# Loading the last four weight units of the second output projection into the raw staging slots

A Trainium2 kernel in raw Bass, reviewed for correctness before it was run.

## The reference

~~~python
import jax, jax.numpy as jnp
from jax import lax
import numpy as np
D_MODEL = 2048
BATCH = 1
SEQ = 512
DEPTH = 1
Q_BLOCK = 128
HEAD_WIDTH = 128
MLA_HEADS = (D_MODEL // 2) // HEAD_WIDTH
MLA_NOPE_DIM = 128
MLA_ROPE_DIM = 64
MLA_V_DIM = 128
MLA_QK_DIM = MLA_NOPE_DIM + MLA_ROPE_DIM
MLA_Q_RANK = 768
MLA_KV_RANK = 512
MLA_WIDTH = MLA_HEADS * MLA_V_DIM
FOX_HEADS = (D_MODEL // 2) // HEAD_WIDTH
FOX_HEAD_DIM = HEAD_WIDTH
FOX_WIDTH = FOX_HEADS * FOX_HEAD_DIM
D_MIX = MLA_WIDTH + FOX_WIDTH
ROPE_THETA = 10000.0
NORM_EPS = 1e-6
IN_SPLITS = (MLA_Q_RANK, MLA_KV_RANK, MLA_ROPE_DIM, MLA_WIDTH,
             FOX_WIDTH, FOX_WIDTH, FOX_WIDTH, FOX_HEADS, FOX_WIDTH)
D_IN = (MLA_Q_RANK + MLA_KV_RANK + MLA_ROPE_DIM + MLA_WIDTH
        + 4 * FOX_WIDTH + FOX_HEADS)
def _rms_norm(x, g):
    xf = x.astype(jnp.float32)
    y = xf * lax.rsqrt(jnp.mean(xf * xf, axis=-1, keepdims=True) + NORM_EPS)
    return (y * g.astype(jnp.float32)).astype(x.dtype)
def _rope_angles(positions, dim):
    inv_freq = ROPE_THETA ** (-jnp.arange(0, dim, 2, dtype=jnp.float32) / dim)
    ang = positions.astype(jnp.float32)[..., None] * inv_freq
    return jnp.cos(ang), jnp.sin(ang)
def _apply_rope(x, cos, sin):
    xf = x.astype(jnp.float32)
    half = xf.shape[-1] // 2
    x1, x2 = xf[..., :half], xf[..., half:]
    out = jnp.concatenate([x1 * cos - x2 * sin, x2 * cos + x1 * sin], axis=-1)
    return out.astype(x.dtype)
def _causal_block_sweep(score_fn, v):
    b, seq = v.shape[0], v.shape[1]
    n_blocks = seq // Q_BLOCK
    key_pos = jnp.arange(seq)
    def one_block(i):
        start = i * Q_BLOCK
        logits = score_fn(start)
        q_pos = start + jnp.arange(Q_BLOCK)
        logits = jnp.where(key_pos[None, :] <= q_pos[:, None], logits, -jnp.inf)
        p = jax.nn.softmax(logits, axis=-1).astype(v.dtype)
        return jnp.einsum('bhqs,bshd->bqhd', p, v)
    out = lax.map(one_block, jnp.arange(n_blocks))
    return out.transpose(1, 0, 2, 3, 4).reshape(b, seq, -1)
def _mla_branch(q_lat, kv_lat, k_rope_raw, g_q, w_uq, g_kv, w_ukv, cos, sin):
    b, s, _ = q_lat.shape
    q = (_rms_norm(q_lat, g_q) @ w_uq).reshape(b, s, MLA_HEADS, MLA_QK_DIM)
    q_nope = q[..., :MLA_NOPE_DIM]
    q_rope = _apply_rope(q[..., MLA_NOPE_DIM:], cos[:, :, None, :], sin[:, :, None, :])
    kv = (_rms_norm(kv_lat, g_kv) @ w_ukv).reshape(b, s, MLA_HEADS, MLA_NOPE_DIM + MLA_V_DIM)
    k_nope, v = kv[..., :MLA_NOPE_DIM], kv[..., MLA_NOPE_DIM:]
    k_rope = _apply_rope(k_rope_raw, cos, sin)
    scale = MLA_QK_DIM ** -0.5
    def score(start):
        qn = lax.dynamic_slice_in_dim(q_nope, start, Q_BLOCK, axis=1)
        qr = lax.dynamic_slice_in_dim(q_rope, start, Q_BLOCK, axis=1)
        s_nope = jnp.einsum('bqhd,bshd->bhqs', qn, k_nope, preferred_element_type=jnp.float32)
        s_rope = jnp.einsum('bqhr,bsr->bhqs', qr, k_rope, preferred_element_type=jnp.float32)
        return (s_nope + s_rope) * scale
    return _causal_block_sweep(score, v)
def _fox_branch(q, k, v, f_logit, b_forget):
    b, s, _ = q.shape
    q = q.reshape(b, s, FOX_HEADS, FOX_HEAD_DIM)
    k = k.reshape(b, s, FOX_HEADS, FOX_HEAD_DIM)
    v = v.reshape(b, s, FOX_HEADS, FOX_HEAD_DIM)
    log_f = jax.nn.log_sigmoid(f_logit.astype(jnp.float32) + b_forget.astype(jnp.float32))
    c = jnp.cumsum(log_f, axis=1).transpose(0, 2, 1)
    scale = FOX_HEAD_DIM ** -0.5
    def score(start):
        qb = lax.dynamic_slice_in_dim(q, start, Q_BLOCK, axis=1)
        cq = lax.dynamic_slice_in_dim(c, start, Q_BLOCK, axis=2)
        logits = jnp.einsum('bqhd,bshd->bhqs', qb, k, preferred_element_type=jnp.float32) * scale
        return logits + cq[:, :, :, None] - c[:, :, None, :]
    return _causal_block_sweep(score, v)
def _hybrid_layer(x, cos, sin, g_pre, w_in, g_q, w_uq, g_kv, w_ukv, b_forget, w_out, g_post):
    h = _rms_norm(x, g_pre)
    proj = h @ w_in
    split_points = np.cumsum(IN_SPLITS)[:-1].tolist()
    (q_lat, kv_lat, k_rope_raw, gate_mla,
     fq, fk, fv, f_logit, gate_fox) = jnp.split(proj, split_points, axis=-1)
    o_mla = _mla_branch(q_lat, kv_lat, k_rope_raw, g_q, w_uq, g_kv, w_ukv, cos, sin) * jax.nn.silu(gate_mla)
    o_fox = _fox_branch(fq, fk, fv, f_logit, b_forget) * jax.nn.silu(gate_fox)
    o = jnp.concatenate([o_mla, o_fox], axis=-1) @ w_out
    return x + _rms_norm(o, g_post)
def first_inputs(seed: int = 0) -> dict:
    key = jax.random.key(seed)
    ks = jax.random.split(key, 12)
    f32 = jnp.float32
    x = jax.random.normal(ks[0], (BATCH, SEQ, D_MODEL), f32)
    offsets = jax.random.randint(ks[1], (BATCH, 1), 0, 1024, dtype=jnp.int32)
    positions = jnp.arange(SEQ, dtype=jnp.int32)[None, :] + offsets
    g_pre = 1.0 + 0.02 * jax.random.normal(ks[2], (DEPTH, D_MODEL), f32)
    w_in = jax.random.normal(ks[3], (DEPTH, D_MODEL, D_IN), f32) * D_MODEL ** -0.5
    g_q_latent = 1.0 + 0.02 * jax.random.normal(ks[4], (DEPTH, MLA_Q_RANK), f32)
    w_uq = jax.random.normal(ks[5], (DEPTH, MLA_Q_RANK, MLA_HEADS * MLA_QK_DIM), f32) * MLA_Q_RANK ** -0.5
    g_kv_latent = 1.0 + 0.02 * jax.random.normal(ks[6], (DEPTH, MLA_KV_RANK), f32)
    w_ukv = jax.random.normal(ks[7], (DEPTH, MLA_KV_RANK, MLA_HEADS * (MLA_NOPE_DIM + MLA_V_DIM)), f32) * MLA_KV_RANK ** -0.5
    b_forget = 3.0 + 0.1 * jax.random.normal(ks[8], (DEPTH, FOX_HEADS), f32)
    w_out = jax.random.normal(ks[9], (DEPTH, D_MIX, D_MODEL), f32) * D_MIX ** -0.5
    g_post = 1.0 + 0.02 * jax.random.normal(ks[10], (DEPTH, D_MODEL), f32)
    return {"x": x, "positions": positions, "g_pre": g_pre, "w_in": w_in,
            "g_q_latent": g_q_latent, "w_uq": w_uq, "g_kv_latent": g_kv_latent,
            "w_ukv": w_ukv, "b_forget": b_forget, "w_out": w_out, "g_post": g_post}
def first_block(x, positions, g_pre, w_in, g_q_latent, w_uq, g_kv_latent, w_ukv, b_forget, w_out, g_post):
    cos, sin = _rope_angles(positions, MLA_ROPE_DIM)
    for l in range(DEPTH):
        x = _hybrid_layer(x, cos, sin, g_pre[l], w_in[l], g_q_latent[l], w_uq[l],
                          g_kv_latent[l], w_ukv[l], b_forget[l], w_out[l], g_post[l])
    return x
D_MIX_2 = D_MODEL
RMS_EPS = 1e-6
NEG_INF = -1e30
TINY = 1e-30
WIDTH_A = D_MIX_2 // 2
HEAD_DIM_A = 128
N_HEADS_A = WIDTH_A // HEAD_DIM_A
N_KV_A = 2
GROUP_A = N_HEADS_A // N_KV_A
KV_A = N_KV_A * HEAD_DIM_A
CMP_BLOCK = 32
CMP_STRIDE = 16
CMP_HIDDEN = 256
SEL_BLOCK = 64
SEL_TOPK = 16
SEL_Q_CHUNK = 32
WIN_A = 512
FORCE_SCORE = 1e4
WIDTH_B = D_MIX_2 - WIDTH_A
HEAD_DIM_B = 64
N_HEADS_B = WIDTH_B // HEAD_DIM_B
N_KV_B = 2
GROUP_B = N_HEADS_B // N_KV_B
KV_B = N_KV_B * HEAD_DIM_B
WIN_B = 128
IN_SIZES = (WIDTH_A, KV_A, KV_A, KV_A, KV_A, KV_A, KV_A, WIDTH_A, 3 * N_HEADS_A,
            WIDTH_B, KV_B, KV_B, WIDTH_B)
D_IN_2 = 2 * WIDTH_A + 6 * KV_A + 3 * N_HEADS_A + 2 * WIDTH_B + 2 * KV_B
def _rmsnorm(x, g):
    xf = x.astype(jnp.float32)
    y = xf * lax.rsqrt(jnp.mean(xf * xf, axis=-1, keepdims=True) + RMS_EPS)
    return (y * g.astype(jnp.float32)).astype(x.dtype)
def _heads(t, n, d):
    return t.reshape(t.shape[0], t.shape[1], n, d)
def _rope(x):
    S, d = x.shape[1], x.shape[-1]
    inv = ROPE_THETA ** (-jnp.arange(0, d, 2, dtype=jnp.float32) / d)
    ang = jnp.arange(S, dtype=jnp.float32)[:, None] * inv[None, :]
    cos = jnp.cos(ang)[None, :, None, :]
    sin = jnp.sin(ang)[None, :, None, :]
    xf = x.astype(jnp.float32)
    x1, x2 = xf[..., : d // 2], xf[..., d // 2:]
    return jnp.concatenate([x1 * cos - x2 * sin, x2 * cos + x1 * sin], axis=-1).astype(x.dtype)
def _masked_softmax(s, mask, sink=None):
    s = jnp.where(mask, s.astype(jnp.float32), NEG_INF)
    m = jnp.max(s, axis=-1, keepdims=True)
    if sink is not None:
        m = jnp.maximum(m, sink)
    e = jnp.where(mask, jnp.exp(s - m), 0.0)
    denom = jnp.sum(e, axis=-1, keepdims=True)
    if sink is not None:
        denom = denom + jnp.exp(sink - m)
    return e / jnp.maximum(denom, TINY)
def _compress(kv, pos_emb, w1, w2):
    B, S, Hkv, D = kv.shape
    n_c = (S - CMP_BLOCK) // CMP_STRIDE + 1
    idx = jnp.arange(n_c)[:, None] * CMP_STRIDE + jnp.arange(CMP_BLOCK)[None, :]
    blocks = kv[:, idx] + pos_emb[None, None, :, None, :].astype(kv.dtype)
    flat = blocks.transpose(0, 1, 3, 2, 4).reshape(B, n_c, Hkv, CMP_BLOCK * D)
    return jax.nn.silu(flat @ w1) @ w2
def _compressed_attention(q, kc, vc):
    S, D = q.shape[1], q.shape[-1]
    n_c = kc.shape[1]
    s = jnp.einsum('bskgd,bckd->bkgsc', q, kc) * (D ** -0.5)
    ends = jnp.arange(n_c) * CMP_STRIDE + CMP_BLOCK - 1
    mask = ends[None, :] <= jnp.arange(S)[:, None]
    p = _masked_softmax(s, mask)
    o = jnp.einsum('bkgsc,bckd->bskgd', p.astype(vc.dtype), vc)
    return o, p
def _select_blocks(p_cmp, S):
    n_c = p_cmp.shape[-1]
    n_sel = S // SEL_BLOCK
    c_start = np.arange(n_c) * CMP_STRIDE
    j_start = np.arange(n_sel) * SEL_BLOCK
    overlap = (c_start[:, None] < j_start[None, :] + SEL_BLOCK) & (c_start[:, None] + CMP_BLOCK > j_start[None, :])
    p_sel = jnp.einsum('bkgsc,cj->bksj', p_cmp, jnp.asarray(overlap, jnp.float32))
    t = jnp.arange(S)[:, None]
    j = jnp.arange(n_sel)[None, :]
    cur = t // SEL_BLOCK
    forced = (j == 0) | (j == cur) | (j == cur - 1)
    valid = j * SEL_BLOCK <= t
    score = jnp.where(forced, FORCE_SCORE, jnp.where(valid, p_sel, -1.0))
    _, idx = lax.top_k(score, min(SEL_TOPK, n_sel))
    return idx
def _selected_attention(q, k, v, idx):
    B, S, Hkv, G, D = q.shape
    K = idx.shape[-1]
    n_sel = S // SEL_BLOCK
    n_ch = S // SEL_Q_CHUNK
    kb = k.reshape(B, n_sel, SEL_BLOCK, Hkv, D).transpose(0, 3, 1, 2, 4)
    vb = v.reshape(B, n_sel, SEL_BLOCK, Hkv, D).transpose(0, 3, 1, 2, 4)
    gather = jax.vmap(jax.vmap(lambda blocks, i: blocks[i]))
    scale = D ** -0.5
    def chunk_fn(args):
        qc, ic, tc = args
        kg = gather(kb, ic)
        vg = gather(vb, ic)
        s = jnp.einsum('bckgd,bkcnld->bkgcnl', qc, kg) * scale
        tok = ic[..., None] * SEL_BLOCK + jnp.arange(SEL_BLOCK)
        mask = (tok <= tc[None, None, :, None, None])[:, :, None]
        C = qc.shape[1]
        p = _masked_softmax(s.reshape(B, Hkv, G, C, K * SEL_BLOCK), mask.reshape(B, Hkv, 1, C, K * SEL_BLOCK))
        p = p.reshape(B, Hkv, G, C, K, SEL_BLOCK)
        return jnp.einsum('bkgcnl,bkcnld->bckgd', p.astype(vg.dtype), vg)
    qs = jnp.moveaxis(q.reshape(B, n_ch, SEL_Q_CHUNK, Hkv, G, D), 1, 0)
    ids = jnp.moveaxis(idx.reshape(B, Hkv, n_ch, SEL_Q_CHUNK, K), 2, 0)
    ts = jnp.arange(S).reshape(n_ch, SEL_Q_CHUNK)
    o = lax.map(chunk_fn, (qs, ids, ts))
    return jnp.moveaxis(o, 0, 1).reshape(B, S, Hkv, G, D)
def _banded_attention(q, k, v, window, sink=None):
    B, S, Hkv, G, D = q.shape
    nq = S // Q_BLOCK
    kv_len = window + Q_BLOCK
    pad = ((0, 0), (window, 0), (0, 0), (0, 0))
    idx = jnp.arange(nq)[:, None] * Q_BLOCK + jnp.arange(kv_len)[None, :]
    kb = jnp.pad(k, pad)[:, idx]
    vb = jnp.pad(v, pad)[:, idx]
    qb = q.reshape(B, nq, Q_BLOCK, Hkv, G, D)
    s = jnp.einsum('bnqkgd,bnjkd->bnkgqj', qb, kb) * (D ** -0.5)
    key_pos = idx - window
    q_pos = jnp.arange(S).reshape(nq, Q_BLOCK)
    diff = q_pos[:, :, None] - key_pos[:, None, :]
    mask = ((diff >= 0) & (diff < window) & (key_pos[:, None, :] >= 0))[None, :, None, None]
    sink_b = None if sink is None else sink.astype(jnp.float32)[None, None, :, :, None, None]
    p = _masked_softmax(s, mask, sink_b)
    o = jnp.einsum('bnkgqj,bnjkd->bnqkgd', p.astype(vb.dtype), vb)
    return o.reshape(B, S, Hkv, G, D)
def second_inputs(seed: int = 0) -> dict:
    key = jax.random.key(seed)
    ks = jax.random.split(key, 12)
    def nrm(k, shape, scale):
        return jax.random.normal(k, shape, jnp.float32) * scale
    flat_in = CMP_BLOCK * HEAD_DIM_A
    return {
        'x': nrm(ks[0], (BATCH, SEQ, D_MODEL), 1.0),
        'w_in': nrm(ks[1], (DEPTH, D_MODEL, D_IN_2), D_MODEL ** -0.5),
        'cmp_k_w1': nrm(ks[2], (DEPTH, flat_in, CMP_HIDDEN), flat_in ** -0.5),
        'cmp_k_w2': nrm(ks[3], (DEPTH, CMP_HIDDEN, HEAD_DIM_A), CMP_HIDDEN ** -0.5),
        'cmp_v_w1': nrm(ks[4], (DEPTH, flat_in, CMP_HIDDEN), flat_in ** -0.5),
        'cmp_v_w2': nrm(ks[5], (DEPTH, CMP_HIDDEN, HEAD_DIM_A), CMP_HIDDEN ** -0.5),
        'cmp_k_pos': nrm(ks[6], (DEPTH, CMP_BLOCK, HEAD_DIM_A), 0.1),
        'cmp_v_pos': nrm(ks[7], (DEPTH, CMP_BLOCK, HEAD_DIM_A), 0.1),
        'sinks': nrm(ks[8], (DEPTH, N_HEADS_B), 1.0),
        'w_out': nrm(ks[9], (DEPTH, D_MIX_2, D_MODEL), D_MIX_2 ** -0.5),
        'norm_g': 1.0 + nrm(ks[10], (DEPTH, D_MODEL), 0.01),
        'final_g': 1.0 + nrm(ks[11], (D_MODEL,), 0.01),
    }
def second_block(x, w_in, cmp_k_w1, cmp_k_w2, cmp_v_w1, cmp_v_w2, cmp_k_pos, cmp_v_pos, sinks, w_out, norm_g, final_g):
    B, S, _ = x.shape
    offsets = np.cumsum(IN_SIZES)[:-1].tolist()
    for l in range(DEPTH):
        h = _rmsnorm(x, norm_g[l])
        proj = h @ w_in[l]
        (qa, kca, vca, ksa, vsa, kwa, vwa, za, ga,
         qb, kb, vb, zb) = jnp.split(proj, offsets, axis=-1)
        qa = _rope(_heads(qa, N_HEADS_A, HEAD_DIM_A)).reshape(B, S, N_KV_A, GROUP_A, HEAD_DIM_A)
        kc = _compress(_rope(_heads(kca, N_KV_A, HEAD_DIM_A)), cmp_k_pos[l], cmp_k_w1[l], cmp_k_w2[l])
        vc = _compress(_heads(vca, N_KV_A, HEAD_DIM_A), cmp_v_pos[l], cmp_v_w1[l], cmp_v_w2[l])
        o_cmp, p_cmp = _compressed_attention(qa, kc, vc)
        sel_idx = _select_blocks(p_cmp, S)
        o_sel = _selected_attention(qa, _rope(_heads(ksa, N_KV_A, HEAD_DIM_A)), _heads(vsa, N_KV_A, HEAD_DIM_A), sel_idx)
        o_win = _banded_attention(qa, _rope(_heads(kwa, N_KV_A, HEAD_DIM_A)), _heads(vwa, N_KV_A, HEAD_DIM_A), WIN_A)
        gates = jax.nn.sigmoid(ga.astype(jnp.float32)).reshape(B, S, N_KV_A, GROUP_A, 3).astype(x.dtype)
        o_a = gates[..., 0:1] * o_cmp + gates[..., 1:2] * o_sel + gates[..., 2:3] * o_win
        y_a = o_a.reshape(B, S, WIDTH_A) * jax.nn.silu(za)
        qb = _rope(_heads(qb, N_HEADS_B, HEAD_DIM_B)).reshape(B, S, N_KV_B, GROUP_B, HEAD_DIM_B)
        o_b = _banded_attention(qb, _rope(_heads(kb, N_KV_B, HEAD_DIM_B)), _heads(vb, N_KV_B, HEAD_DIM_B),
                                WIN_B, sink=sinks[l].reshape(N_KV_B, GROUP_B))
        y_b = o_b.reshape(B, S, WIDTH_B) * jax.nn.silu(zb)
        x = x + jnp.concatenate([y_a, y_b], axis=-1) @ w_out[l]
    return _rmsnorm(x, final_g)
def setup_inputs(seed=0):
    out = dict(first_inputs(seed))
    for name, value in second_inputs(seed + 1).items():
        if name != "x":
            out[name + "_2"] = value
    return out
def reference(
    x, positions, g_pre, w_in, g_q_latent, w_uq, g_kv_latent, w_ukv, b_forget, w_out, g_post,
    w_in_2, cmp_k_w1_2, cmp_k_w2_2, cmp_v_w1_2, cmp_v_w2_2, cmp_k_pos_2, cmp_v_pos_2, sinks_2,
    w_out_2, norm_g_2, final_g_2,
):
    x = first_block(
        x, positions, g_pre, w_in, g_q_latent, w_uq, g_kv_latent, w_ukv, b_forget, w_out,
        g_post,
    )
    return second_block(
        x, w_in_2, cmp_k_w1_2, cmp_k_w2_2, cmp_v_w1_2, cmp_v_w2_2, cmp_k_pos_2, cmp_v_pos_2,
        sinks_2, w_out_2, norm_g_2, final_g_2,
    )
_drawn_inputs = setup_inputs
def setup_inputs(seed=0):
    import zlib
    import numpy as np
    out = dict(_drawn_inputs(seed))
    spreads = {}
    factors = {'g_q_latent': 8.0,
     'g_kv_latent': 7.053,
     'g_post': 4.019,
     'cmp_k_w1_2': 3.95,
     'cmp_k_w2_2': 3.97,
     'cmp_k_pos_2': 8.0,
     'cmp_v_pos_2': 6.965,
     'sinks_2': 27.795,
     'norm_g_2': 8.0,
     'final_g_2': 32.801}
    for name, (base, spread) in spreads.items():
        noise = np.random.default_rng([zlib.crc32(name.encode()), seed]).standard_normal(out[name].shape)
        drawn = base * np.exp(spread * noise) if base else spread * noise
        out[name] = __import__('jax').numpy.asarray(drawn.astype(out[name].dtype))
    for name, factor in factors.items():
        out[name] = (out[name] * factor).astype(out[name].dtype)
    return out
~~~

## The kernel before

This version failed with a data race:

~~~text
RaceCondition: Single-core race (core 0)
WRITE(raw2_51) without proper synchronization with prior op READ(raw2_51) which is Activation instruction #1090, but this WRITE is only synchronized with Activation instructions through #1089. The current op is SDMA packets on HWDGE queue of SP (qSPDynamicHW) engines 0,1,2,3,4,5,6,7,8,9,10,11,12,13,14,15 (#326 on engine 0).
Prior Instruction I-10422 : ACT Activation out=[dt.float32r@wh3_56_set:[[1024, 128], [1, 1024]]] in=[dt.float32@raw2_51_set:[[1024, 128], [1, 1024]], 0, 1, 0] func=ActivationFunctionType.Copy  update:S[w_hi]+=2
Current Instruction I-406 :  SP DMACopy wait:S[w_lo]>=343 out=[dt.float32@raw2_51_set:[[1024, 128], [1, 1024]]] in=[dt.float32@in_w_set+40632320:[[1024, 128], [1, 1024]]] queue=qSPDynamicHW mode=Copy oob_is_err=True cce_op=AluOpType.bypass single_packet=False ant_dge_precooked=True  update:S[raw_full2]+=16
~~~

Parts that the change does not touch are left out, as marked.

~~~python
import math
from contextlib import ExitStack
import concourse.bass as bass
from concourse import mybir
import numpy as np
F32 = mybir.dt.float32
F32R = mybir.dt.float32r
BF16 = mybir.dt.bfloat16
I32 = mybir.dt.int32
ALU = mybir.AluOpType
ACT = mybir.ActivationFunctionType
AX = mybir.AxisListType
S = 512
P = 128
NQ = S // P
D = 2048
KT = D // P
QR_T, KV_T = 6, 4
NHEAD = 8
NPAIR = 8
NCMP, JB = 31, 32
EPS = 1e-6
NEG = -1e30
LEAST = -3e38
SLOTS = 4
LEAD = 2
U_MISC = 0
U_FOX = 2
U_GATE = U_FOX + 8 * NHEAD
U_LAT = U_GATE + 12
U_G6 = U_LAT + 20
U_MLA = U_G6 + 4
U_OUT1 = U_MLA + 32
U_CMPIN = U_OUT1 + 12 + 8 * 5
U_KV = U_CMPIN + 8
U_KVV = U_KV + 8
U_GA = U_KVV + 24
U_Q0 = U_GA + 2
U_W2 = U_Q0 + 2
U_A = U_W2 + 3
U_KVB = U_A + 4 * (NHEAD - 1)
U_B = U_KVB + 4
U_OUT2 = U_B + 4 * NPAIR
U_LAST = U_OUT2 + 16 + 8 * 4
U_END = U_LAST + 4
N_FOX = 0
N_GATE = N_FOX + 3 * NHEAD
N_LAT = N_GATE + 6
N_G6 = N_LAT + 10
N_MLA = N_G6 + 2
N_OUT1 = N_MLA + 28
N_CMPIN = N_OUT1 + 16
N_KV = N_CMPIN + 4
N_GA = N_KV + 8
N_A = N_GA + 1
N_KVB = N_A + 16
N_B = N_KVB + 2
N_OUT2 = N_B + 16
PAIRS = (5, 4)
FEWER = (4 * 5, 4 * 9)
PAIRS_AT = (U_OUT1 + 12, U_OUT2 + 16)
OUT_U = (U_OUT1, U_OUT2)
OUT_N = (N_OUT1, N_OUT2)
A_FOX, A_MLA, A_A = 0, 8, 16
ROW = [0, 128, 384, 768]
COL = [0, 512, 896, 1152]
CAUSAL = 1280
WROW = [0, 128, 384, 640]
WCOL = [0, 256, 512, 768]
BANDED = 896
EARLY = [10, 11, 8, 9, 0, 1, 2, 3, 4, 5, 6, 12, 13, 14, 15, 7]
NATURAL = list(range(KT))
X_PARTS = [0, 1, 2, 4, 6, 8, 10, 12, 14, KT]
POOL_TILES = 5
WARM_FIRST, WARM_MID, ADDED = 4, 2, 3
STORES = ((5, 7), (7, 9), (0, 2), (9, 11), (11, 13), (2, 4), (13, 15), (4, 5), (15, 16))
TOKENS = (slice(0, 256), slice(256, 512))
ENDING = (TOKENS[1], TOKENS[0])
MLA_TILES = [6, 4, 4, 3, 3, 6, 4, 4]
FIRST_BANK = {2: 0, 3: 1, 4: 2}
PRE = [32, 32, 32, 0]
SC_FOX, SC_MLA, SC_A, SC_B = 128 ** -0.5, 192 ** -0.5, 128 ** -0.5, 64 ** -0.5
class At:
# ... lines 84 to 92 left out
    def round(self):
        fewer = 0 if self.base < U_CMPIN else FEWER[0] if self.base < U_LAST else FEWER[1]
        r = (self.base - fewer) // SLOTS
        return r + self.lap * (self.per // SLOTS) if self.per else r
def lap(h):
    return 16 + 6 * h + (8 if h > 3 else 0)
def conv(w, q, i=0):
    return PAIRS_AT[w] + 8 * q + i
def pair_slot(w, q, i):
    return (conv(w, q, i) + (1 if i == 6 and w == 0 and q == PAIRS[0] - 1 else 0)) % SLOTS
def taken(w, j):
    return OUT_N[w] + j + 1 + (2 if w == 1 and j >= 6 else 0)
def pair_unit(w, q, m):
    return PAIRS_AT[w] - (0, FEWER[0])[w] + 4 * q + m
def build(nc, t):
    ctx = ExitStack()
    with ctx:
        _build(nc, t, ctx)
def _build(nc, d, ctx):
# ... lines 112 to 114 left out
    def place(name, shape, dtype=F32, offset=None):
# ... lines 116 to 121 left out
        return nc.alloc_sbuf_tensor_at(name, shape, dtype, offset=offset)
    raw = [place(f"raw{s}", [P, 1024]) for s in range(SLOTS)]
    wh = [place(f"wh{s}", [P, 1024], F32R) for s in range(SLOTS)]
    wl = [place(f"wl{s}", [P, 1024], F32R) for s in range(SLOTS)]
# ... lines 126 to 207 left out
            return place(name + "_h", shape, F32R, first), place(name + "_l", shape, F32R, second)
        end = where + 4352
        last = at["ptl"] + 5120 if g else end + 10240
        ksx = both(f"ks{g}", [P, 32 + S], where, where + 2176)
        return {"ksx": ksx, "kc": [part[:, 0:32] for part in ksx], "ks": [part[:, 32:32 + S] for part in ksx],
                "kw": both(f"kw{g}", [P, S], end, end + 2048),
                "vs": both(f"vs{g}", [P, NQ, P], end + 4096, end + 6144),
                "vw": both(f"vw{g}", [P, NQ, P], end + 8192, last)}
    kvg = [group_kv(0, kv0), group_kv(1, at["o"] + 8 * 2048)]
    q2 = pair("q2", [P, S], offset=kv0 + 16640)
    pc = place("pc", [P, NQ, 32], offset=kv0 + 20736)
    pc3 = place("pc3", [P, NQ, 96], offset=kv0 + 21248)
    ptc = place("ptc", [96, S], F32R, at["yv"])
    cmp_in = [place("cmp_k", [P, 2, S], offset=at["ptl"]), place("cmp_v", [P, 2, S], offset=at["vs0_h"])]
    blk = place("blk", [P, JB // 2, 64], offset=kv0 + 16640)
    blkp = [place("blk_k", [P, JB, 2 * 64], F32R, at["o"]), place("blk_v", [P, JB, 2 * 64], F32R, at["gate"])]
    hid = place("hid", [64, 2 * P], offset=at["o"])
    hide = place("hide", [64, 2 * P], offset=at["o"] + 1024)
    hsum = place("hsum", [64, 2 * P], offset=at["o"] + 4096)
    hidp = (place("hid_h", [P, 2, 2, 64], F32R, at["o"] + 2048),
            place("hid_l", [P, 2, 2, 64], F32R, at["o"] + 3072))
    vct = place("vct", [P, 2, 96], offset=kv0 + 20736)
    kbb = pair("kbb", [P, S], offset=kv0)
    vbz = (place("vbz_h", [P, 2, NQ, P], F32R, kv0 + 4096), place("vbz_l", [P, 2, NQ, P], F32R, kv0 + 8192))
    oh = [place("oh0", [P, KT, 256], offset=kv0 + 4096), place("oh1", [P, KT, 256], offset=at["xh"])]
    xr2 = [place("xr20", [P, S], offset=stage), place("xr21", [P, S], offset=stage + 2048)]
    names = [("g_pre", 16), ("g_q", QR_T), ("g_kv", KV_T), ("g_post", 16), ("g_2", 16), ("g_fin", 16),
             ("bf", 32), ("sinks", 16), ("invf", 1), ("sgn64", 1), ("rowok", 4), ("pos_k", 32), ("pos_v", 32)]
    cv, n = {}, 0
    for name, w in names:
        cv[name] = (n, w)
        n += w
    def c(name, j=0, w=1):
        return cvec[:, cv[name][0] + j:cv[name][0] + j + w]
    def bank(name):
        return ctx.enter_context(nc.psum_tensor(name, [P, S], F32))
    sb = [bank(f"scores{i}") for i in range(4)]
    pj = [bank(f"strip{i}") for i in range(2)]
    po, px = bank("outputs"), bank("odds")
    def pair_banks(w, q):
        n = OUT_N[w] % 2
        return (sb[0], sb[1], sb[2]) if q % 2 == 0 else (pj[n], pj[1 - n], po)
    def pair_raw(w, m):
        return raw[(PAIRS_AT[w] + m) % SLOTS]
    def pair_from(w, i):
        return wsum if i == 3 else pair_raw(w, {0: 0, 1: 0, 2: 2, 4: 2, 5: 3, 6: 1}[i])
    last_bank = ((sb[2], sb[3]), (pj[1 - N_OUT2 % 2], pj[N_OUT2 % 2]))
    def sem(name):
        return ctx.enter_context(nc.semaphore(name))
    raw_full = [sem(f"raw_full{s}") for s in range(SLOTS)]
    w_hi, w_lo, w_used = sem("w_hi"), sem("w_lo"), sem("w_used")
    cvec_in, consts_in, x_in = sem("cvec_in"), sem("consts_in"), [sem(f"x_in{i}") for i in range(9)]
    pos_in, tri_in, tab2_in = sem("pos_in"), sem("tri_in"), sem("tab2_in")
    x_hi, x_lo, sq_done, sq_used = sem("x_hi"), sem("x_lo"), sem("sq_done"), sem("sq_used")
    acc_ready, sum_done, ms_done, rs_done, rb_done = (sem("acc_ready"), sem("sum_done"), sem("ms_done"),
                                                      sem("rs_done"), sem("rb_done"))
    y_done, ev_act, r_done = sem("y_done"), sem("ev_act"), sem("r_done")
    vt_done = sem("vt_done")
    s_done, nm_done, p_exp, p_norm = sem("s_done"), sem("nm_done"), sem("p_exp"), sem("p_norm")
    pn_tile, pn_head = sem("pn_tile"), sem("pn_head")
    inv_done, p_wide = sem("inv_done"), sem("p_wide")
    pt_done, pt_hi, pt_lo, pv_done, o_done = (sem("pt_done"), sem("pt_hi"), sem("pt_lo"), sem("pv_done"),
                                              sem("o_done"))
    sc_done, pc_exp, pc_norm, ptc_done, ptc_hi, ptc_lo = (sem("sc_done"), sem("pc_exp"), sem("pc_norm"),
                                                          sem("ptc_done"), sem("ptc_hi"), sem("ptc_lo"))
    red, tab, lfs, lft, cumd = sem("red"), sem("tab"), sem("lfs"), sem("lft"), sem("cumd")
    lat_act, cumh, cum_out = sem("lat_act"), sem("cumh"), sem("cum_out")
    bias_in, bias_masked = sem("bias_in"), sem("bias_masked")
    xn_in, xn_done, xn_out = sem("xn_in"), sem("xn_done"), sem("xn_out")
    xn_in2 = sem("xn_in2")
    xr1_in, xr1c_in, x_added = sem("xr1_in"), sem("xr1c_in"), [sem(f"x_added{i}") for i in range(4)]
    gad, hact, hdve, hpe, fin, stored = sem("gad"), sem("hact"), sem("hdve"), sem("hpe"), sem("fin"), sem("stored")
    blk_made, blk_hi, blk_lo, hid_turned = sem("blk_made"), sem("blk_hi"), sem("blk_lo"), sem("hid_turned")
    prescaled, fin_pool = sem("prescaled"), sem("fin_pool")
    kraw_in, kr_roped, kr_hi = sem("kraw_in"), sem("kr_roped"), sem("kr_hi")
    scaled, part_done = sem("scaled"), sem("part_done")
    low_out, low_in = sem("low_out"), sem("low_in")
    warm = sem("warm")
    t_made, t_hi, t_lo, t4_hi, t4_lo = sem("t_made"), sem("t_hi"), sem("t_lo"), sem("t4_hi"), sem("t4_lo")
    c12_out = sem("c12_out")
    res_in, r_added = [sem(f"res_in{i}") for i in range(6)], sem("r_added")
    s_made, p1_out, w_part = sem("s_made"), sem("p1_out"), sem("w_part")
    blk_zero = sem("blk_zero")
    diag_done, spread = sem("diag_done"), sem("spread")
    vg_hi, vg_lo = sem("vg_hi"), sem("vg_lo")
    four_done, raw_first, first_hi, first_lo = sem("four_done"), sem("raw_first"), sem("first_hi"), sem("first_lo")
    block = ctx.enter_context(nc.Block())
    @block.sync
    def _(sp):
        sp.dma_start(cvec[:, :n], d["cvec"]).then_inc(cvec_in, 16)
        def x_part(i):
            tiles = slice(X_PARTS[i], X_PARTS[i + 1])
            sp.dma_start(o[:, tiles, :], d["xt"][:, tiles, :]).then_inc(x_in[i], 16)
        def first_unit(u):
            sp.dma_start(raw[u % SLOTS][:, :], d["w"][u, :, :]).then_inc(raw_full[u % SLOTS], 16)
        sp.dma_start(raw[0][:, 0:512], d["w"][0, :, 0:512]).then_inc(raw_first, 16)
        x_part(0)
        sp.dma_start(raw[0][:, 512:1024], d["w"][0, :, 512:1024]).then_inc(raw_full[0], 16)
        x_part(1)
        for u in range(1, 4):
            first_unit(u)
            x_part(u + 1)
        for i in range(5, 9):
            sp.wait_ge(w_lo, i - 4)
            x_part(i)
            first_unit(i - 1)
            if i == 5:
                for dst, name in ((ident, "ident"), (ones, "ones"), (mrow, "mrow"), (mwin, "mwin"), (maskc, "maskc")):
                    sp.dma_start(dst[:, :], d[name]).then_inc(consts_in, 16)
        def loads(first, end, fewer):
            with sp.Fori(first, end) as r:
                for s in range(SLOTS):
                    sp.wait_ge(w_lo, r * SLOTS + (s + 1 - SLOTS))
                    sp.dma_start(raw[s][:, :],
                                 d["w"][bass.ds(r * SLOTS + (s - fewer), 1), :, :].rearrange("a p n -> p (a n)"))\
                      .then_inc(raw_full[s], 16)
        def load(u, fewer):
            sp.wait_ge(w_lo, u + 1 - SLOTS)
            sp.dma_start(raw[u % SLOTS][:, :], d["w"][u - fewer, :, :]).then_inc(raw_full[u % SLOTS], 16)
        def pair_loads(w):
            for q_ in range(1, PAIRS[w]):
                for m in (0, 2, 3, 1):
                    u = pair_unit(w, q_, m)
                    sp.wait_ge(w_lo, conv(w, q_ - 1, (4, 8, 5, 6)[m]))
                    sp.dma_start(raw[u % SLOTS][:, :], d["w"][u, :, :]).then_inc(raw_full[u % SLOTS], 16)
        def up_to(first, last, fewer):
            whole = -(-first // SLOTS)
            for u in range(first, whole * SLOTS):
                load(u, fewer)
            loads(whole, last // SLOTS, fewer)
            for u in range(last // SLOTS * SLOTS, last):
                load(u, fewer)
        up_to(2 * SLOTS, conv(0, 0, 4), 0)
        pair_loads(0)
        for m in (0, 2, 3, 1):
            u = U_CMPIN + m
            sp.wait_ge(w_lo, conv(0, PAIRS[0] - 1, (4, 8, 5, 6)[m]))
            sp.dma_start(raw[u % SLOTS][:, :], d["w"][u - FEWER[0], :, :]).then_inc(raw_full[u % SLOTS], 16)
        up_to(U_CMPIN + 4, conv(1, 0, 4), FEWER[0])
        pair_loads(1)
        for u in range(U_LAST, U_END):
            load(u, FEWER[1])
        for hf in range(2):
            for j0, j1 in STORES:
                if j0 < POOL_TILES:
                    sp.wait_ge(fin_pool, hf * POOL_TILES + j1)
                else:
                    sp.wait_ge(fin, hf * (KT - POOL_TILES) + j1 - POOL_TILES)
                sp.dma_start(d["out"][:, 1 - hf, j0:j1, :], oh[hf][:, j0:j1, :]).then_inc(stored, 16)
        sp.wait_ge(stored, 16 * 2 * len(STORES))
    @block.gpsimd
    def _(g):
        g.memset(nrt[:, :], 0.0).then_inc(warm, 1)
        g.wait_ge(x_in[1], 16)
        g.dma_start(posi[:, :], d["pos"]).then_inc(pos_in, 16)
        g.wait_ge(x_lo, KT)
        g.dma_start(trif[:, :], d["tri"]).then_inc(tri_in, 16)
        for h in range(NHEAD):
            if h:
                g.wait_ge(nm_done, h)
            g.dma_start(mfox[:, :], d["mfox"]).then_inc(bias_in, 16)
            if h == 0:
                g.wait_ge(cumh, 1)
                for t in range(NQ):
                    w = P * (t + 1)
                    g.dma_start(d["decay"][:, ROW[t]:ROW[t] + w], cum[:, 0:w]).then_inc(cum_out, 16)
                g.wait_ge(cum_out, 16 * NQ)
            g.wait_ge(bias_in, 16 * (h + 1))
            g.dma_start(mfox[:, :], d["decay"][h:h + 1, :].to_broadcast((P, CAUSAL)), accum_op=ALU.add)\
             .then_inc(bias_masked, 16)
        g.wait_ge(w_used, conv(0, PAIRS[0] - 1, 5))
        g.dma_start(xr1[:, :, :], d["xt"][:, 0:2, :]).then_inc(xr1_in, 16)
        g.dma_start(xr1c[:, :, :], d["xt"][:, 2:3, :]).then_inc(xr1c_in, 16)
        g.wait_ge(w_used, conv(0, PAIRS[0] - 1, 6))
        g.dma_start(cos2[:, :], d["cos_a"]).then_inc(tab2_in, 16)
        g.dma_start(sin2[:, :], d["sin_a"]).then_inc(tab2_in, 16)
        g.memset(blk[:, :, :], 0.0).then_inc(blk_zero, 1)
        def x_is_added(j):
            g.wait_ge(x_added[j % 4], 16 * (j // 4 + (j % 4 >= ADDED)))
        def xn_store(k0):
            g.dma_start(d["xn"][:, k0:k0 + 4, :], o[:, k0:k0 + 4, :]).then_inc(xn_out, 16)
        for j in range(ADDED, KT):
            if j >= ADDED + 4:
                x_is_added(j - 4)
            g.wait_ge(scaled, j + 1 - ADDED)
            g.dma_start(o[:, j, :], d["xt"][:, j, :], accum_op=ALU.add).then_inc(x_added[j % 4], 16)
            if j == 7:
                g.wait_ge(xn_done, ADDED)
            if j in (7, 11, 15):
                xn_store(j - 7)
        for j in range(12, KT):
            x_is_added(j)
        xn_store(12)
        g.wait_ge(r_done, N_KVB)
        g.dma_start(cos2[:, :], d["cos_b"]).then_inc(tab2_in, 16)
        g.dma_start(sin2[:, :], d["sin_b"]).then_inc(tab2_in, 16)
        g.wait_ge(o_done, 32)
        for j in range(4):
            if j >= 2:
                g.wait_ge(y_done, N_OUT2 + j - 1)
            g.dma_start(xr2[j % 2][:, :], d["xn"][:, j, :]).then_inc(xn_in if j % 2 == 0 else xn_in2, 16)
        def residual(j):
            g.dma_start(o[:, j, :], d["xn"][:, j, :]).then_inc(res_in[j // 2 - 2], 16)
        g.wait_ge(t_made, 8 + 6)
        residual(4)
        residual(5)
        g.wait_ge(t_made, 8 + 8)
        g.dma_start(o[:, 14:16, TOKENS[1]], d["xn"][:, 14:16, TOKENS[1]]).then_inc(res_in[5], 16)
        residual(6)
        residual(7)
        for q_ in range(PAIRS[1]):
            j, i = 6 + 2 * q_, PAIRS[0] + q_
            g.wait_ge(res_in[1 + q_], 32)
            for part, tile, tokens, done in ((p16, j, 1, 1), (p1, j + 1, 0, 1), (p15, j + 1, 1, 2)):
                g.wait_ge(w_part, 3 * i + done)
                g.tensor_tensor(o[:, tile, TOKENS[tokens]], o[:, tile, TOKENS[tokens]], part[:, :], ALU.add)\
                 .then_inc(r_added, 1)
            if q_ == 0:
                g.wait_ge(t4_lo, 4)
            if q_ < PAIRS[1] - 1:
                residual(j + 2)
                residual(j + 3)
            else:
                g.dma_start(o[:, 14:16, TOKENS[0]], d["xn"][:, 14:16, TOKENS[0]]).then_inc(res_in[5], 16)
        g.wait_ge(prescaled, POOL_TILES)
        for hf in range(2):
            g.wait_ge(rb_done, 5 + hf)
            for j in range(POOL_TILES):
                g.tensor_tensor(oh[hf][:, j, :], o[:, j, ENDING[hf]], rb[:, ENDING[hf]], ALU.mult).then_inc(fin_pool, 1)
    def three(pe, out, ah, al, bh, bl, first, last, shared=False):
        pe.matmul(out, ah, bh, start=first, stop=False, skip_group_check=shared)
        pe.matmul(out, ah, bl, start=False, stop=False, skip_group_check=shared)
        return pe.matmul(out, al, bh, start=False, stop=last, skip_group_check=shared)
    def unit(pe, u, tiles, out, first, last, operand=(xh, xl), ready=None, free=None, used=True):
        s = u.slot()
        pe.wait_ge(w_lo, u(1))
        if free is not None:
            pe.wait_ge(y_done, free)
        for i, (a, b) in enumerate(tiles):
            if ready is not None:
                pe.wait_ge(ready[0], ready[1] + b + 1)
            cols = slice(128 * a, 128 * a + 128)
            ins = three(pe, out, wh[s][:, cols], wl[s][:, cols], operand[0][:, b, :], operand[1][:, b, :],
                        first and i == 0, last and i == len(tiles) - 1)
        if used:
            ins.then_inc(w_used, 1)
    def half(pe, u, n_at, h, free, ready=None, into=None):
        unit(pe, u, [(i, 8 * h + i) for i in range(8)], (into or pj[n_at % 2])[:, :], h == 0, h == 1,
             ready=ready, free=free if h == 0 else None)
    def pe_scores(pe, a, qq, kk, stacked=None):
        plain = stacked is None
        for t in range(NQ):
            keys = slice(0, P * (t + 1))
            mine = slice(P * t, P * t + P)
            out = sb[t][:, keys]
            ins = three(pe, out, qq[0][:, mine], qq[1][:, mine], kk[0][:, keys], kk[1][:, keys], True, plain)
            if stacked is not None:
                pe.matmul(out, stacked[:, mine], kr[0][:, keys], start=False, stop=False)
                ins = pe.matmul(out, stacked[:, mine], kr[1][:, keys], start=False, stop=True)
            ins.then_inc(s_done, 1)
    def pe_turn(pe, a):
        pe.wait_ge(p_norm, a + 1)
        for t in range(NQ):
            for w in range(t, NQ):
                ins = pe.transpose(sb[t][:, P * (w - t):P * (w - t) + P], prob[:, ROW[w] + P * t:ROW[w] + P * t + P],
                                   ident[:, :])
            ins.then_inc(pt_done, 1)
    def pe_out(pe, a, vv, first=True, last=True, outs_done=None):
        if first and outs_done is not None:
            pe.wait_ge(o_done, outs_done)
        for t in range(NQ):
            pe.wait_ge(pt_lo, 4 * a + t + 1)
            cols = slice(COL[t], COL[t] + S - P * t)
            ins = three(pe, po[:, P * t:S], vv[0][:, t, :], vv[1][:, t, :], pth[:, cols], ptl[:, cols],
                        first and t == 0, last and t == NQ - 1)
        if last:
            ins.then_inc(pv_done, 1)
    def pe_turn_v(pe, strip, into=px, rests=1):
        pe.wait_ge(y_done, strip)
        pe.wait_ge(r_done, strip - rests)
        for t in range(NQ):
            ins = pe.transpose(into[:, P * t:P * t + P], yv[:, P * t:P * t + P], ident[:, :])
        ins.then_inc(vt_done, 1)
    def pe_together(pe, u, n_at, steps, count, order=NATURAL, strips=(0, 1)):
        for j in steps:
            pe.wait_ge(x_lo, count + j + 1)
            for s in strips:
                at_ = At(u + 2 * (j // 8) + s)
                if j % 8 == 0:
                    pe.wait_ge(w_lo, at_(1))
                if j == 0 and n_at + s >= 2:
                    pe.wait_ge(y_done, n_at + s - 1)
# ... lines 500 to 504 left out
    def pe_four(pe, u0, count, outs, summed, halved=False):
        for u in range(8):
            steps = [(2 * u + a, s) for a in range(2) for s in range(4)]
            slot = (u0 + u) % SLOTS
            if not halved and u < 7:
                pe.wait_ge(w_hi, u0 + u + 1)
                for j in (2 * u, 2 * u + 1):
                    at_ = 512 * (j % 2)
                    pe.wait_ge(x_hi, count + j + 1)
                    for s in range(4):
                        pe.matmul(outs[s][:, :], wh[slot][:, at_ + P * s:at_ + P * s + P], xh[:, j, :],
                                  start=j == 0, stop=False)
                    pe.wait_ge(w_lo, u0 + u + 1)
                    for s in range(4):
                        pe.matmul(outs[s][:, :], wl[slot][:, at_ + P * s:at_ + P * s + P], xh[:, j, :],
# ... lines 520 to 539 left out
            for j, s in steps:
                if s == 0:
                    pe.wait_ge(x_lo, count + j + 1)
                    pe.wait_ge(w_lo, u0 + u + 1)
                cols = slice(512 * (j % 2) + P * s, 512 * (j % 2) + P * s + P)
                ins = three(pe, outs[s][:, :], wh[slot][:, cols], wl[slot][:, cols], xh[:, j, :], xl[:, j, :],
# ... lines 546 to 552 left out
    def pe_values(pe, u0, first):
        for u in range(8):
# ... lines 555 to 571 left out
            for i, (j, t) in enumerate(steps):
                if first and t == 0:
                    pe.wait_ge(x_lo, j + 1)
                if i == 0 or t == 0:
                    pe.wait_ge(w_lo, u0 + u + 1)
                cols = slice(512 * (j % 2), 512 * (j % 2) + 512)
                ins = three(pe, sb[t][:, :], xh[:, j, P * t:P * t + P], xl[:, j, P * t:P * t + P],
# ... lines 579 to 612 left out
    def _(pe):
# ... lines 614 to 750 left out
        def product(w, q, i, out, first, bh, bl):
            pe.wait_ge(w_lo, conv(w, q, 8 if i == 6 else i + 1))
            slot = pair_slot(w, q, i)
            for k_ in range(8):
# ... lines 755 to 762 left out
        def strip_pairs(w):
            for q_ in range(PAIRS[w]):
                bx, bz, by = pair_banks(w, q_)
                i = q_ + w * PAIRS[0]
                pe.wait_ge(y_done, taken(w, 2 * q_ + 3) + (3 if w == 1 and q_ == 0 else 0))
                product(w, q_, 0, bx, True, *of_x(0, TOKENS[0]))
# ... lines 769 to 780 left out
                pe.wait_ge(p1_out, i + 1)
                if w == 1 and q_ == PAIRS[1] - 1:
                    half_sums(0)
                product(w, q_, 6, bx, False, *of_x(8, TOKENS[0]))
# ... lines 785 to 799 left out
        def w1_unit(i):
# ... lines 801 to 803 left out
            u = At(U_KVV + 3 * (i // 2) + 1 + i % 2)
            pe.wait_ge(w_lo, u(1))
            for a in range(4):
                j = 4 * (i % 8) + a
# ... lines 808 to 820 left out
        def gate_half(h):
            u = At(U_GA + h)
            pe.wait_ge(w_lo, u(1))
            if h == 0:
                pe.wait_ge(y_done, N_GA - 1)
# ... lines 826 to 841 left out
        u = At(U_W2)
        pe.wait_ge(w_lo, u(1))
        pe.wait_ge(r_done, N_A)
        for which in range(2):
# ... lines 846 to 965 left out
        def odd_strip(j, hf, steps):
            for k_ in steps:
                u = (U_OUT2 + 12, U_LAST)[hf] + 2 * (j - 14) + k_ // 8
                if k_ % 8 == 0:
                    pe.wait_ge(w_lo, u + 1)
                cols = slice(P * (k_ % 8), P * (k_ % 8) + P)
                s = u % SLOTS
# ... lines 973 to 1001 left out
        half_spread(0, (po,))
        pe.wait_ge(c12_out, PAIRS[0] + PAIRS[1])
        odd_strip(14, 1, range(KT))
        pe.wait_ge(y_done, taken(1, 13))
# ... lines 1006 to 1010 left out
    def act_hi(a, u, cols=1024, used=None):
        s = u.slot()
        a.wait_ge(raw_full[s], (u.round() + 1) * 16)
        if u.per or u.base >= SLOTS:
            a.wait_ge(w_used, u(1 - SLOTS) if used is None else used)
        a.activation(wh[s][:, :cols], raw[s][:, :cols], ACT.Copy).then_inc(w_hi, 1)
    def act_part(a, n_, dst, src):
        a.wait_ge(y_done, n_ + 1)
# ... lines 1019 to 1049 left out
    def _(a):
        a.wait_ge(cvec_in, 16)
        a.activation(nms[:, 0:1], c("invf"), ACT.Sin)
        a.wait_ge(raw_first, 16)
        a.activation(wh[0][:, 0:512], raw[0][:, 0:512], ACT.Copy).then_inc(first_hi, 1)
        for j in range(KT):
            if j in X_PARTS:
                a.wait_ge(x_in[X_PARTS.index(j)], 16)
            a.activation(xh[:, j, :], o[:, j, :], ACT.Copy, scale=c("g_pre", j)).then_inc(x_hi, 1)
            if j == 0:
                a.wait_ge(raw_full[0], 16)
                a.activation(wh[0][:, 512:1024], raw[0][:, 512:1024], ACT.Copy).then_inc(w_hi, 1)
            if j >= 2:
                a.wait_ge(sq_used, j - 1)
# ... lines 1064 to 1266 left out
        def pair_hi(w, q, i):
            if q == PAIRS[w]:
                act_hi(a, At(conv(w, q, i)))
                return
            if i in (0, 5, 6):
                u = pair_unit(w, q, {0: 0, 5: 3, 6: 1}[i])
                a.wait_ge(raw_full[u % SLOTS], (u // SLOTS + 1) * 16)
            else:
                a.wait_ge(s_made, 4 * (q + w * PAIRS[0]) + {3: 1, 1: 2, 2: 3, 4: 4}[i])
            a.wait_ge(w_used, conv(w, q, i - 3) + (pair_slot(w, q, i) - conv(w, q, i)) % SLOTS)
            a.activation(wh[pair_slot(w, q, i)][:, :], pair_from(w, i)[:, :], ACT.Copy)\
             .then_inc(w_hi, 2 if i == 6 else 1)
        def last_tile(w, b):
            a.wait_ge(w_used, conv(w, 0))
            a.activation(xh[:, 4 * b:4 * b + 4, TOKENS[1]], o[:, 8 + 4 * b:12 + 4 * b, TOKENS[0]], ACT.Copy)\
             .then_inc(t4_hi, 1)
# ... lines 1283 to 1323 left out
        def first_block(q):
            a.wait_ge(w_used, conv(0, q, 8))
            a.wait_ge(y_done, taken(0, 6 + 2 * q))
            a.activation(o[:, 6 + 2 * q, TOKENS[0]], pair_banks(0, q)[0][:, 0:256], ACT.Copy).then_inc(y_done, 1)
        def strip_pairs(w):
            for q_ in range(PAIRS[w]):
                bx, _, _ = pair_banks(w, q_)
                j = 6 + 2 * q_
# ... lines 1332 to 1336 left out
                if q_ > 0:
                    square_of(w, j - 1, j - 2)
                a.wait_ge(w_used, conv(w, q_, 1))
                a.wait_ge(y_done, taken(w, j - 1))
                a.activation(p1[:, :], bx[:, 0:256], ACT.Copy).then_inc(p1_out, 1)
# ... lines 1342 to 1347 left out
                if q_ == 0:
                    last_tile(w, 0)
                    last_tile(w, 1)
                if w == 1 and q_ == PAIRS[1] - 2:
                    for k_ in range(POOL_TILES):
                        a.activation(o[:, k_, :], o[:, k_, :], ACT.Copy, scale=c("g_fin", k_)).then_inc(prescaled, 1)
                    a.activation(nms[:, 8:9], c("invf"), ACT.Sqrt)
                if w == 1 and q_ == PAIRS[1] - 1:
                    part_square(13, 1, w_part, 3 * (PAIRS[0] + q_) + 3)
                    a.wait_ge(r_done, N_OUT2 + 15)
                    part_square(12, 1, c12_out, PAIRS[0] + PAIRS[1])
                pair_hi(w, q_ + 1, 0)
                pair_hi(w, q_ + 1, 1)
        before_pairs(0)
        strip_pairs(0)
        square_of(0, KT - 1, KT - 2)
        act_hi(a, At(U_CMPIN + 2), used=conv(0, PAIRS[0] - 1, 6))
        a.wait_ge(r_done, N_OUT1 + KT - 1)
        a.activation(e_t[:, TOKENS[1]], o[:, KT - 2, TOKENS[1]], ACT.Square)
        a.wait_ge(w_used, conv(0, PAIRS[0] - 1, 8))
        a.activation(e_t[:, TOKENS[0]], pair_banks(0, PAIRS[0] - 1)[0][:, 0:256], ACT.Square).then_inc(ev_act, 1)
        first_block(PAIRS[0] - 1)
        act_root(a, 3)
        act_hi(a, At(U_CMPIN + 3))
# ... lines 1372 to 1528 left out
        act_root(a, 5, 2, 4)
        act_hi(a, At(U_END - 2))
        act_hi(a, At(U_END - 1))
        a.wait_ge(r_done, N_OUT2 + KT)
        part_square(13, 0, y_done, taken(1, 12))
# ... lines 1534 to 1544 left out
    def lo(v_, u, cols=1024):
        s = u.slot()
        v_.wait_ge(w_hi, u(1))
        v_.tensor_tensor(wl[s][:, :cols], raw[s][:, :cols], wh[s][:, :cols].bitcast(F32), ALU.subtract)\
          .then_inc(w_lo, 1)
    def take(v_, n_, bank_, used, times, dst, done=w_used):
        v_.drain()
# ... lines 1552 to 1650 left out
    def _(v_):
# ... lines 1652 to 1679 left out
        v_.wait_ge(first_hi, 1)
        v_.tensor_tensor(wl[0][:, 0:512], raw[0][:, 0:512], wh[0][:, 0:512].bitcast(F32), ALU.subtract)\
          .then_inc(first_lo, 1)
        def x_rest(j, src, g_, count):
# ... lines 1684 to 1693 left out
        for j in range(KT):
# ... lines 1695 to 1697 left out
            if j == 0:
                v_.wait_ge(w_hi, 1)
                v_.tensor_tensor(wl[0][:, 512:1024], raw[0][:, 512:1024], wh[0][:, 512:1024].bitcast(F32), ALU.subtract)\
                  .then_inc(w_lo, 1)
            else:
                square_in(j - 1, 0)
# ... lines 1704 to 1992 left out
        def pair_lo(w, q, i):
            if q == PAIRS[w]:
                lo(v_, At(conv(w, q, i)))
                return
            slot = pair_slot(w, q, i)
            v_.wait_ge(w_hi, conv(w, q, 8 if i == 6 else i + 1))
            v_.tensor_tensor(wl[slot][:, :], pair_from(w, i)[:, :], wh[slot][:, :].bitcast(F32), ALU.subtract)\
              .then_inc(w_lo, 2 if i == 6 else 1)
        def loaded(w, q, m):
            u = pair_unit(w, q, m)
            v_.wait_ge(raw_full[u % SLOTS], (u // SLOTS + 1) * 16)
        def first_sum(w, q):
            loaded(w, q, 0)
# ... lines 2006 to 2094 left out
        def strip_pairs(w):
            for q_ in range(PAIRS[w]):
                bx, bz, by = pair_banks(w, q_)
                j = 6 + 2 * q_
                i = q_ + w * PAIRS[0]
                more = q_ < PAIRS[w] - 1
                if q_ > 0:
                    if w == 1:
# ... lines 2103 to 2108 left out
                v_.wait_ge(p1_out, i + 1)
                v_.wait_ge(w_used, conv(w, q_, 2))
                v_.tensor_tensor(p16[:, :], by[:, 0:256], p1[:, :], ALU.add).then_inc(w_part, 1)
                pair_lo(w, q_, 4)
                if q_ > 0:
                    squared(w, j - 1)
                pair_lo(w, q_, 5)
                v_.wait_ge(w_used, conv(w, q_, 3))
                v_.tensor_tensor(p15[:, :], bz[:, 0:256], p1[:, :], ALU.add).then_inc(w_part, 1)
                pair_lo(w, q_, 6)
# ... lines 2119 to 2121 left out
                v_.drain()
                v_.wait_ge(w_used, conv(w, q_, 4))
                if w == 1:
                    v_.wait_ge(res_in[1 + q_], 32)
# ... lines 2126 to 2129 left out
                elif w == 1:
                    squared_half(1, taken(1, 12) - 4)
                v_.wait_ge(w_used, conv(w, q_, 5))
                whole_part(w, o[:, j, TOKENS[1]], bz, p16, c12_out)
                if w == 1 and not more:
# ... lines 2135 to 2137 left out
                if more:
                    second_sum(w, q_ + 1)
                v_.wait_ge(w_used, conv(w, q_, 6))
                whole_part(w, o[:, j + 1, TOKENS[0]], by, p1, y_done)
                if more:
# ... lines 2143 to 2146 left out
        def first_block(q):
            j = 6 + 2 * q
            v_.wait_ge(w_used, conv(1, q, 8))
            v_.tensor_tensor(o[:, j, TOKENS[0]], pair_banks(1, q)[0][:, 0:256], o[:, j, TOKENS[0]], ALU.add)\
              .then_inc(y_done, 1)
# ... lines 2152 to 2270 left out
        def lo_gate(h):
            s = (U_GA + h) % SLOTS
            v_.wait_ge(w_hi, U_GA + h + 1)
            v_.tensor_tensor(wl[s][:, :], raw[s][:, :], wh[s][:, :].bitcast(F32), ALU.subtract)
            v_.drain()
            tiles = [part[s][:, :].rearrange("p (k c) -> p k c", k=8) for part in (wh, wl)]
            v_.tensor_copy(tiles[0][:, :, 32:56], tiles[1][:, :, 0:24].bitcast(F32)).then_inc(w_lo, 1)
        def value_rest(j):
            rest_v(v_, N_KV + 4 + j - 4, kvg[j // 2][("vs", "vw")[j % 2]])
# ... lines 2280 to 2487 left out
        strip_pairs(1)
        first_block(PAIRS[1] - 1)
        def scale_out(hf):
            for j in range(POOL_TILES, KT):
                v_.scalar_tensor_tensor(oh[hf][:, j, :], o[:, j, ENDING[hf]], c("g_fin", j),
                                        (po, sb[3])[hf][:, 0:256], ALU.mult, ALU.mult).then_inc(fin, 1)
        def last_evac(j):
            v_.wait_ge(part_done, j + 1)
            dst = o[:, 14 + j, TOKENS[0]]
            v_.tensor_tensor(dst, last_bank[1][j][:, 0:256], dst, ALU.add).then_inc(y_done, 1)
        lo(v_, At(U_END - 2))
        lo(v_, At(U_END - 1))
        squared_half(0, N_OUT2 - 4 + KT + 1)
        squared_half(0, N_OUT2 - 4 + KT + 2)
# ... lines 2502 to 2511 left out
def kernel(**inputs):
# ... lines 2513 to 2589 left out
    for j in list(range(6)) + [14, 15] + list(range(6, KT)):
        strip(wo2, P * j + r(P))
    first = U_OUT2 - FEWER[0]
    units[first + 1], units[first + 2] = units[first + 2], units[first + 1]
    assert len(units) == U_END - FEWER[1]
    inv64 = (np.float32(10000.0) ** (-r(0, 64, 2).astype(f) / np.float32(64))).astype(f)
    inv128 = (np.float32(10000.0) ** (-r(0, 128, 2).astype(f) / np.float32(128))).astype(f)
# ... lines 2597 to 2603 left out
    bf = np.broadcast_to(np.tile(a["b_forget"][0], NQ), (P, 4 * NHEAD))
# ... lines 2605 to 2629 left out
    d = {k_: nc.dram_tensor(f"in_{k_}", v_.shape, mybir.dt.from_np(v_.dtype), kind="ExternalInput").ap()
         for k_, v_ in arrays.items()}
    d["decay"] = nc.dram_tensor("decay", (NHEAD, CAUSAL), F32, kind="Internal").ap()
    d["xn"] = nc.dram_tensor("xn", (P, KT, S), F32, kind="Internal").ap()
    d["out"] = nc.dram_tensor("out", (P, 2, KT, 256), F32, kind="ExternalOutput").ap()
# ... lines 2635 to 2639 left out
~~~

## The change

The second output projection ends with four ordinary weight units, `U_LAST` to `U_END - 1`, which follow its last Winograd-style pair of strips. Their DMAs now use the scheme already used between pairs and after the first projection. They are issued in the order 0, 2, 3, 1, and each waits for the `w_lo` count at which the last pair has finished with that raw slot. This frees each slot at its real last use and keeps the weight stream ahead of the conversions.

~~~diff
--- before.py
+++ after.py
@@ -344,10 +344,12 @@
             sp.wait_ge(w_lo, conv(0, PAIRS[0] - 1, (4, 8, 5, 6)[m]))
             sp.dma_start(raw[u % SLOTS][:, :], d["w"][u - FEWER[0], :, :]).then_inc(raw_full[u % SLOTS], 16)
         up_to(U_CMPIN + 4, conv(1, 0, 4), FEWER[0])
         pair_loads(1)
-        for u in range(U_LAST, U_END):
-            load(u, FEWER[1])
+        for m in (0, 2, 3, 1):
+            u = U_LAST + m
+            sp.wait_ge(w_lo, conv(1, PAIRS[1] - 1, (4, 8, 5, 6)[m]))
+            sp.dma_start(raw[u % SLOTS][:, :], d["w"][u - FEWER[1], :, :]).then_inc(raw_full[u % SLOTS], 16)
         for hf in range(2):
             for j0, j1 in STORES:
                 if j0 < POOL_TILES:
                     sp.wait_ge(fin_pool, hf * POOL_TILES + j1)
~~~

## The check

The check is the build for the chip, then a run in the instruction-level simulator with its race detector on. The run must end, and the outputs must be finite and agree with the reference within bounds. The ways it can end:

A. it passes
B. a data race: two accesses to the same memory (SBUF, PSUM or DRAM) that nothing orders, a PSUM bank conflict among them
C. a semaphore race: a wait that different increments can meet, or an increment or clear that is not ordered with a wait and can change what the wait sees
D. deadlock or hang: instructions wait on each other for ever, whether the build finds the cycle, the simulator stops, or the run times out
E. NaN or inf turns up in an output or on the way
F. wrong values: finite, but they differ from the reference by more than the check allows
G. a read of memory that was never written or still holds another tile's data, or an access out of bounds
H. the build refuses the kernel: no space, an operand or instruction that the hardware rules do not allow, or a check of the builder such as low-precision accumulation
I. the chip stops the program with an error

## The review, before the run

**What the change must order.** `PAIRS_AT[1]` is 313, so the last pair has `conv(1, 3, i)` = 337 + i, and `U_LAST` is 345. Both 313 and 345 are 1 modulo 4. Part m of the pair and unit `U_LAST + m` therefore share a slot: m = 0, 1, 2, 3 gives raw1, raw2, raw3, raw0.

**The old race.** Unit 346 (raw2) waited for `w_lo` ≥ 343, the count after product 5's low part. `pair_from` gives product 6 `pair_raw(w, 1)`, which is raw2, and its conversion adds 2. It is finished only at 345. The reported read is wh3 from raw2 with `w_hi += 2`, which is that conversion.

**The new waits, slot by slot.**
- m = 0, raw1: `w_lo` ≥ 341. Products 0 and 1 read it, and their low parts end at 338 and 339. Safe.
- m = 2, raw3: ≥ 342. Products 2 and 4 read it; product 4's low part gives 342. Safe.
- m = 3, raw0: ≥ 343. Product 5 reads it and gives 343. Safe.
- m = 1, raw2: ≥ 345. Product 6's `then_inc(w_lo, 2 if i == 6 else 1)` goes from 343 to 345. Safe.

ACT's reads are covered too. `pair_lo` waits for `w_hi` before its subtraction, so a `w_lo` count implies that the ACT copy is done. The DVE sums that read or rewrite raw come before the conversions that use them. Their bodies are not shown, but `pair_loads` uses the same thresholds for earlier pairs.

**Indices and arrival counts.** `u - FEWER[1]` gives 309 to 312; the last pair unit is 308 and there are 313 units. `At.round` gives 77 for 309 to 311 and 78 for 312, matching the per-slot load counts. `raw_full` is one semaphore per slot, so the changed issue order cannot satisfy the wrong wait. Each slot's previous load was consumed before the next is issued.

**Deadlock.** SP stops longest at 345. That count needs `pair_hi(1, 3, 6)`, which waits for `w_used` ≥ 340, and then `pair_lo(1, 3, 6)`, which follows `p15`. Neither needs a unit from 345 on. The consumer of 346, `pair_hi(w, q_ + 1, 1)`, comes at the end of the last trip. Units 347 and 348 now load before 346, and they are used later. The first projection closes the same way with `U_CMPIN + m`. No cycle.

**Converted slots wh/wl.** Unit 345 reuses wh1 after `w_used` ≥ 342 (product 4). Unit 346 reuses wh2 after 343 (product 5). Unit 347 reuses wh3 at ≥ 344, which only product 6 can satisfy if it adds 2 there, as the `conv(..., 8)` waits imply. Unit 348 reuses wh0 at ≥ 345. Safe.

**After the old stopping point.** The earlier run stopped before the tail could be judged.
- `odd_strip(14, 1)` is meant for `last_bank[1][0]`, pj0. That is the last pair's bz, and `c12_out` ≥ 9 covers its last read.
- Strip 15 then takes pj1, the last pair's bx. `y_done` ≥ `taken(1, 13)` = 149 matches the final `first_block`.
- The visible `y_done` arithmetic agrees: 141 before the pairs and two per pair make 149.
- Store thresholds end at `fin` 11 and `fin_pool` 5 per half, matching the loops.
- `oh1` overlays `xh`; its GpSimd writes wait behind `rb_done` ≥ 6, which should follow the last matmul.

**Numerics.** The same values reach the same slots; no arithmetic changes. PSUM, dtypes and shapes are untouched.

**Least trust.** The hidden tail deserves it: `half_sums`, `half_spread` into po (the last pair's by) and the last squares. A second missed ordering there would be a race, and final values had not been compared when the old run stopped.

Chances: A 0.71, B 0.13, C 0.02, D 0.04, E 0.01, F 0.06, G 0.02, H 0.01, I 0.00.

Forecast: A.

## The result

The version passed the check. It also gave the right result on a Trainium2 chip.

## Why

**What the earlier run fixes.** The failed run names a DMA into raw2 that waits for `w_lo` ≥ 343. It also names an ACT copy from raw2 to wh3 that adds 2 to `w_hi`. The source offset is 40632320, and 40632320 / 131072 = 310, which is unit 346 less `FEWER[1]` = 36. `load` gave it 346 + 1 - 4 = 343.

The copy is product 6 of the last pair. `conv(1, 3, 6)` is 343, so `pair_slot` gives wh3, and `pair_from` gives `pair_raw(w, 1)`, which is raw[314 % 4] = raw2. The copy's `.then_inc(w_hi, 2 if i == 6 else 1)` agrees with the report.

**Why 343 was too early.** In the last pair the low parts of products 0 to 5 bring `w_lo` to 338 through 343. Product 6 adds 2 in one step and brings it to 345. A count of 343 proves that the conversions through product 5 are finished; product 6's DVE subtraction still has to read raw2, and its ACT copy may still have to. The rule "four units back" in `load` assumes that unit u's raw slot was last read by conversion u - 4. The pair breaks that, because seven products draw on four raw slots and one sum.

**What orders raw2 now.** The wait is `conv(1, PAIRS[1] - 1, 8)` = 345. Only `pair_lo(1, 3, 6)` can reach it. That call first waits `v_.wait_ge(w_hi, conv(w, q, 8 if i == 6 else i + 1))`, which is `w_hi` ≥ 345, so the ACT copy has ended as well.

**The three loosened waits.** Under `load`, units 345, 347 and 348 waited for 342, 344 and 345. They now wait for 341, 342 and 343, so the change also removed slack.
- raw1 feeds products 0 and 1, which end at 338 and 339.
- raw3 feeds products 2 and 4, which end at 340 and 342.
- raw0 feeds product 5, which ends at 343.

Each wait is at or above the last conversion. For raw3 and raw0 there is no slack: one less would bring back the same kind of race (not run). The DVE sums that also touch these slots are in lines left out. `pair_loads` uses the same four offsets, `(4, 8, 5, 6)`, for earlier pairs, and the race detector accepted the whole run.

**Order of issue.** The thresholds 341, 342, 343, 345 rise, so no wait holds back a later load whose own threshold is already met. The order 0, 1, 2, 3 with the same thresholds should also be correct, with units 347 and 348 held behind the wait for 345 (not run).

**No cycle.** On SP, the wait for 345 stands after the last pair's own loads in `pair_loads(1)`. On DVE, the increment that meets it stands after `p15`, which needs `w_used` ≥ 340 and `p1_out`. Neither depends on a tail unit. ACT converts unit 346 only in `pair_hi(w, q_ + 1, 1)`, at the end of the last trip.

**Right data in the right slot.** The sources are units 309 to 312 of 313. `u % SLOTS` is also how `odd_strip` picks the slot of these units (the body of `At.slot` is not shown), and because 36 is a multiple of `SLOTS`, the source index u - 36 names the same slot. `round` gives 77, 77, 77 and 78, matching one load per round. With `FEWER[0]` the sources would be 325 to 328, past the end of the array (not run).

**Not settled.** The listing does not show the bodies of the sums or much of the final PE section. That these are safe rests on the passing run, not on lines that can be read here.

## On a chip

A simulator pass does not by itself show how DMA completions arrive on hardware. The Trainium skill's page "DMA: Bandwidth & Descriptors" says that the engines of one DMA finish independently, that only the full 16 means the data has landed, and that two DMAs in flight on one semaphore can satisfy a wait early. The code gives each raw slot its own `raw_full[s]` and gates each reload of a slot on `w_lo`, and the chip run reported here gave the right result.

## The review in hindsight

The forecast was right. The step that decided it was the slot-by-slot table: it set each new wait against the product that last reads that slot, and it tied the reported read of raw2 to product 6, whose low part moves `w_lo` from 343 to 345. It then closed the ACT side with the `w_hi` wait in `pair_lo`, so that one count covers both readers.

The review was also right to go past the old stopping point, into `odd_strip`, the `y_done` count of 149 and the store thresholds, since a failed run says nothing about what follows. It said openly that the sums' bodies were not visible and that it relied on `pair_loads`.

One thing could have been said more sharply. Three of the four waits became weaker than before, by 1, 2 and 2, so these were the only places where the edit itself could have added a race on a raw slot. The review checked them but did not single them out.

## What to carry to other kernels

When a staging slot is recycled by a count such as "four conversions back", check that the slot's last reader really is the conversion that the count proves. Where a phase reads its slots out of order or more than once, as the pairs do here, derive each reload's wait from that slot's last use on every engine that reads or rewrites it, at the phase's exit as well as inside it. When such a fix replaces a uniform wait, list old and new thresholds side by side, because the waits that became weaker need the same proof as the one that was wrong.
